# A change to a kernel

A Trainium2 kernel in raw Bass. Each change is traced through the code before it is run; then its result is given, and at the end why.

## The inputs

From the reference program:

~~~python
D_MODEL = 1024
BATCH = 1
SEQ = 1024
DEPTH = 2
DEC_BATCH = 8
DEC_SEQ = 1
PAST_LEN = 4096
PAGE_SIZE = 128
N_A_LAYERS = DEPTH // 2
N_B_LAYERS = DEPTH - N_A_LAYERS
HEAD_DIM = 64
A_GROUPS = ((128, 1), (512, 4), (2048, 16))
N_GROUPS = len(A_GROUPS)
A_HEADS = D_MODEL // (2 * HEAD_DIM)
B_HEADS = D_MODEL // HEAD_DIM
B_KV_HEADS = 2
B_WINDOW = 128
D_FF = 2816
CONV_W = 3
ROPE_THETA = 10000.0
EPS = 1e-6
BLOCK = 128
kernel_name = "yoco_dilated_swa_sink_convffn_step"
_drawn_inputs = setup_inputs
def setup_inputs(seed: int = 0) -> dict:
    key = jax.random.key(seed)
    ks = iter(jax.random.split(key, 40))
    def nrm(shape, scale):
        return scale * jax.random.normal(next(ks), shape, jnp.float32)
    def gain(shape):
        return 1.0 + 0.05 * jax.random.normal(next(ks), shape, jnp.float32)
    def a_cache(window):
        return nrm((N_A_LAYERS, DEC_BATCH, 2, min(window, PAST_LEN), A_HEADS, HEAD_DIM), 1.0)
    tap_bias = (jnp.arange(CONV_W) == CONV_W - 1).astype(jnp.float32)[None, :, None]
    return {
        "x_prompt": nrm((BATCH, SEQ, D_MODEL), 1.0),
        "x_sample": nrm((DEC_BATCH, DEC_SEQ, D_MODEL), 1.0),
        "cache_a_kv_w128": a_cache(A_GROUPS[0][0]),
        "cache_a_kv_w512": a_cache(A_GROUPS[1][0]),
        "cache_a_kv_w2048": a_cache(A_GROUPS[2][0]),
        "cache_b_kv": nrm((DEC_BATCH, 2, min(B_WINDOW, PAST_LEN), B_KV_HEADS, HEAD_DIM), 1.0),
        "state_ffn_conv": nrm((DEPTH, DEC_BATCH, CONV_W - 1, 2 * D_FF), 1.0),
        "attn_norm_g": gain((DEPTH, D_MODEL)),
        "ffn_norm_g": gain((DEPTH, D_MODEL)),
        "a_w_in": nrm((N_A_LAYERS, D_MODEL, 3 * N_GROUPS * A_HEADS * HEAD_DIM), D_MODEL ** -0.5),
        "a_q_norm_g": gain((N_A_LAYERS, N_GROUPS, HEAD_DIM)),
        "a_k_norm_g": gain((N_A_LAYERS, N_GROUPS, HEAD_DIM)),
        "a_w_out": nrm((N_A_LAYERS, A_HEADS * HEAD_DIM, D_MODEL), (A_HEADS * HEAD_DIM) ** -0.5),
        "b_kv_norm_g": gain((D_MODEL,)),
        "b_w_kv": nrm((D_MODEL, 2 * B_KV_HEADS * HEAD_DIM), D_MODEL ** -0.5),
        "b_k_norm_g": gain((HEAD_DIM,)),
        "b_w_q": nrm((N_B_LAYERS, D_MODEL, B_HEADS * HEAD_DIM), D_MODEL ** -0.5),
        "b_q_norm_g": gain((N_B_LAYERS, HEAD_DIM)),
        "b_sinks": nrm((N_B_LAYERS, B_HEADS), 1.0),
        "b_w_out": nrm((N_B_LAYERS, B_HEADS * HEAD_DIM, D_MODEL), (B_HEADS * HEAD_DIM) ** -0.5),
        "ffn_w_up": nrm((DEPTH, D_MODEL, 2 * D_FF), D_MODEL ** -0.5),
        "ffn_conv_w": nrm((DEPTH, CONV_W, 2 * D_FF), 0.3) + tap_bias,
        "ffn_conv_b": nrm((DEPTH, 2 * D_FF), 0.02),
        "ffn_w_down": nrm((DEPTH, D_FF, D_MODEL), D_FF ** -0.5),
    }
def setup_inputs(seed=0):
    import zlib
    import numpy as np
    out = dict(_drawn_inputs(seed))
    spreads = {}
    factors = {'a_q_norm_g': 7.068, 'b_q_norm_g': 8.0, 'b_sinks': 7.785}
    for name, (base, spread) in spreads.items():
        noise = np.random.default_rng([zlib.crc32(name.encode()), seed]).standard_normal(out[name].shape)
        drawn = base * np.exp(spread * noise) if base else spread * noise
        out[name] = __import__('jax').numpy.asarray(drawn.astype(out[name].dtype))
    for name, factor in factors.items():
        out[name] = (out[name] * factor).astype(out[name].dtype)
    return out
~~~

## The kernel

This version passes the check below. Parts that the changes do not touch are left out, as marked.

~~~python
from contextlib import ExitStack
import numpy as np
import concourse.bass as bass
from concourse import mybir
F32 = mybir.dt.float32
F32R = mybir.dt.float32r
BF16 = mybir.dt.bfloat16
ALU = mybir.AluOpType
ACT = mybir.ActivationFunctionType
AX_X = mybir.AxisListType.X
P = 128
D = 1024
KC = D // P
SEQ = 1024
NS = 8
T = SEQ + NS
NT = 3
TH = T // NT
HD = 64
# ... lines 20 to 26 left out
EPS = 1e-6
SCALE = HD ** -0.5
MASKED = -1e30
RING = 3
BODY = 6
A_CHUNKS = 36
NTILE = SEQ // P
U_QKV = RING
# ... lines 35 to 43 left out
C_ID, C_ONES, C_E64, C_E128, C_BLK, C_ROT = 0, 128, 256, 264, 272, 400
C_MASK = 528
C_COS, C_SIN = C_MASK + 7 * P, C_MASK + 7 * P + T
C_END = C_SIN + T
# ... lines 48 to 82 left out
def build(nc, a, outs):
    with ExitStack() as ctx:
        def sb(name, shape, dt=F32):
            return ctx.enter_context(nc.sbuf_tensor(name, shape, dt))
        def sem(name):
            return ctx.enter_context(nc.semaphore(name))
        hT = sb("hT", [P, KC, T])
        xh = sb("xh", [P, KC, T], F32R)
        xl = sb("xl", [P, KC, T], F32R)
        w_raw = sb("w_raw", [P, RING, 1024])
        w_hi = sb("w_hi", [P, RING, 1024], F32R)
        w_lo = sb("w_lo", [P, RING, 1024], F32R)
        f_hi = sb("f_hi", [P, 2, T], F32R)
        f_lo = sb("f_lo", [P, 2, T], F32R)
        cst = sb("cst", [P, C_BLK])
        head_ops = sb("head_ops", [P, 2, P], F32R)
        rope = sb("rope", [P, 2, T])
        masks = sb("masks", [P, 7 * P], BF16)
        sel = sb("sel", [16, NTILE, P])
        top = sb("top", [P, 1])
        rinv = sb("rinv", [P, T])
# ... lines 104 to 109 stand in the diff
        neg_sink = sb("neg_sink", [P, 2 * B_CHUNKS])
        sink_col = sb("sink_col", [P, 1])
        ARENA = 10824
        arena = sb("arena", [P, ARENA])
        acc = ctx.enter_context(nc.psum_tensor("acc", [P, 6, 512], F32))
        aux = ctx.enter_context(nc.psum_tensor("aux", [P, 2, 512], F32))
        ident = cst[:, C_ID:C_ID + P]
        ones = cst[:, C_ONES:C_ONES + P]
        blk, rot = head_ops[:, 0, :], head_ops[:, 1, :]
        def carve(*sizes):
            at, views = 0, []
            for s in sizes:
                views.append(arena[:, at:at + s])
                at += s
            assert at <= ARENA, at
            return views
        scratch = nc.dram_tensor("scratch", [46, P, T], F32).ap()
        stats = nc.dram_tensor("stats", [2, NG, 32, P], F32).ap()
# ... lines 128 to 134 stand in the diff
        conv_in = sem("conv_in")
        gains_set = sem("gains_set")
        tab_turned = sem("tab_turned")
        tab_set = sem("tab_set")
        w_landed = [sem(f"w_landed{i}") for i in range(RING)]
        hi_ready = sem("hi_ready")
        lo_ready = sem("lo_ready")
        w_used = sem("w_used")
        w_scaled = sem("w_scaled")
        n_sq = sem("n_sq")
        n_mm = sem("n_mm")
        n_stat = sem("n_stat")
        n_add = sem("n_add")
        n_x = sem("n_x")
        n_hi = sem("n_hi")
        n_lo = sem("n_lo")
        n_lo_odd = sem("n_lo_odd")
        third_full = sem("third_full")
# ... lines 153 to 241 left out
        WB = Window()
# ... lines 243 to 267 left out
        def load(sp, src, u0, m=0, i=0):
            slot, u, _ = unit_at(u0, m, i)
            sp.wait_ge(lo_ready, u - RING + 1)
            sp.dma_start(w_raw[:, slot, :].rearrange("p (k n) -> p k n", n=src.shape[-1]), src) \
                .then_inc(w_landed[slot], 16)
        def split_hi(act, u0, m=0, i=0):
            slot, u, use = unit_at(u0, m, i)
            if m == 0 and U_KV <= u0 < U_BOUT:
                act.wait_ge(w_scaled, u0 - U_KV + 1)
            else:
                act.wait_ge(w_landed[slot], 16 * use)
            act.wait_ge(w_used, u - RING + 1)
            act.copy(w_hi[:, slot, :], w_raw[:, slot, :]).then_inc(hi_ready, 1)
# ... lines 281 to 283 left out
        def split_lo(pool, u0, m=0, i=0):
            slot, u, _ = unit_at(u0, m, i)
            pool.wait_ge(hi_ready, u + 1)
            pool.tensor_tensor(w_lo[:, slot, :], w_raw[:, slot, :], w_hi[:, slot, :].bitcast(F32),
                               ALU.subtract).then_inc(lo_ready, 1)
        def scaled_units_pool(pool, u0, u1):
            for u in range(u0, u1):
                slot, _, use = unit_at(u)
                w = w_raw[:, slot, :].rearrange("p (k n) -> p k n", n=P)
                pool.wait_ge(w_landed[slot], 16 * use)
                pool.tensor_tensor(w, w, norm_g[:, 2 if u < U_BQ else 3, :].unsqueeze(2).to_broadcast([P, KC, P]),
                                   ALU.mult).then_inc(w_scaled, 1)
                split_lo(pool, u)
        def units_pool(pool, u0, u1):
            loops = (u1 - u0) // RING
            if loops:
                with pool.Fori(0, loops) as i:
                    for e in range(RING):
                        split_lo(pool, u0 + e, RING, i)
            for u in range(u0 + RING * loops, u1):
                split_lo(pool, u)
        def product(pe, out, whi, wlo, ahi, alo, first, last):
            pe.matmul(out, whi, ahi, start=first, stop=False)
            pe.matmul(out, whi, alo, start=False, stop=False)
            return pe.matmul(out, wlo, ahi, start=False, stop=last)
        def normed_product(pe, slot, n):
            w1 = w_hi[:, slot, :].rearrange("p (k n) -> p k n", n=P)
            w2 = w_lo[:, slot, :].rearrange("p (k n) -> p k n", n=P)
            for e, j in enumerate(split_rows(n)):
                wait_normed(pe, n, e)
                if e == STAT_AT and n in LATE:
                    norm_pe(pe, n)
                for t in range(NT):
                    mm = product(pe, acc_set(0)[:, t, :], w1[:, j, :], w2[:, j, :],
                                 xh[:, j, TH * t:TH * t + TH], xl[:, j, TH * t:TH * t + TH], e == 0, e == KC - 1)
# ... lines 319 to 325 stand in the diff
            k = split_rows(n)[e]
            if n == 1:
                act.wait_ge(h_added, k + 1)
                act.wait_ge(ZA.spread, STEPS_A)
                if k < 4:
                    act.wait_ge(w_used, U_FFN0)
            else:
                act.wait_ge(w_used, U_FFN1)
                act.wait_ge(h_added, ADDED["b"] + k + 1)
# ... lines 335 to 341 stand in the diff
            return x.rearrange("p (t n) -> p t n", n=TH)
        def acc_set(n):
            return acc[:, 3 * (n % 2):3 * (n % 2) + 3, 0:TH]
        def wcols(w, c, width=P):
            return w.rearrange("(k p) (c n) -> p k c n", p=P, n=width)[:, :, c, :]
        w_in = a["a_w_in"].rearrange("l k n -> (l k) n")
# ... lines 348 to 378 stand in the diff
                    [(36, 1, a["b_k_norm_g"]), (38, 8, a["b_q_norm_g"][0])]:
                sp.dma_start(head_rows[c0:c0 + n, :].rearrange("c (h d) -> c h d", h=2),
                             g.unsqueeze(0).unsqueeze(0).to_broadcast([n, 2, HD])).then_inc(tab_in, 16)
# ... lines 382 to 394 stand in the diff
                sp.dma_start(cw_stage[l][0:2 * FC, 3 * P:4 * P],
                             a["ffn_conv_b"][l].rearrange("(c f) -> c f", f=P)).then_inc(conv_in, 16)
                for t in range(2):
# ... lines 398 to 426 stand in the diff
                pe.wait_ge(tab_set, n - 1)
            if part == 0:
                for t in range(4):
                    mm = pe.transpose(aux[:, 0, 2 * FC * t:2 * FC * (t + 1)], cw_stage[l][0:2 * FC, P * t:P * t + P],
                                      ident[0:2 * FC, 0:2 * FC])
            else:
                if n >= 2:
                    pe.wait_ge(tab_set, n)
                for s in range(4):
                    q = 4 * (part - 1) + s
# ... lines 437 to 454 stand in the diff
            if part == 0:
                v.tensor_copy(cw[:, l, :, :], aux[:, 0, 0:8 * FC].rearrange("p (t c) -> p t c", t=4)).then_inc(tab_set, 1)
            else:
                v.tensor_copy(st_T[:, l, 4 * part - 4:4 * part, :],
# ... lines 459 to 469 stand in the diff
                    .then_inc(const_set, 1)
            v.memset(top[:], 3e38).then_inc(const_set, 1)
            v.tensor_scalar(neg_sink[:], neg_sink[:], -1.0, None, ALU.mult).then_inc(const_set, 1)
            v.wait_ge(gains_set, 2)
            v.tensor_scalar(sink_col[:], sink_col[:], 1.0 / SCALE, None, ALU.mult).then_inc(const_set, 1)
        CONSTS_SET = 8
# ... lines 476 to 484 stand in the diff
            for k in range(1, KC, 2):
# ... lines 486 to 492 stand in the diff
                act.wait_ge(n_add, 7 * STAT[n] + k - 2)
            act.activation(sq_sum if k == 0 else sq_n[k % 2], hT[:, k, :], ACT.Square).then_inc(n_sq, 1)
        def square_dve(v, n, k):
            v.wait_ge(n_sq, 8 * STAT[n] + k + 1)
            if k:
# ... lines 498 to 510 stand in the diff
            for t in range(NT):
# ... lines 512 to 527 stand in the diff
        FIRST_SPLIT = 29
        CH = 2
        CH_B = CH + A_CHUNKS
        Q_B = 24
        qg, sq_p, rr, ob0, ob1, t1b, t2b, lnb = carve(T, T, T, T, T, 2 * TH, 2 * TH, 2 * TH)
        outb = [ob0, ob1]
        sq_hi, qg_hi, sq_lo, qg_lo = f_hi[:, 0, :], f_hi[:, 1, :], f_lo[:, 0, :], f_lo[:, 1, :]
        def third(x, t):
            return x[:, TH * t:TH * t + TH]
        def counts_pe(pe):
            pe.sem_inc(w_used, RING)
            pe.sem_inc(third_full, 2 * CH)
        def counts_act(act):
            act.sem_inc(hi_ready, RING)
            act.sem_inc(acc_evac, 3 * CH)
        def proj_normed(pe, c, u0, n):
            pe.wait_ge(lo_ready, u0 + 1)
            pe.wait_ge(acc_evac, 3 * c - 3)
            for t, mm in enumerate(normed_product(pe, u0 % RING, n)):
                mm.then_inc(w_used if t == NT - 1 else third_full, 1)
        def proj_main(pe, c, k, u0, m, i, t):
            slot, u, _ = unit_at(u0, m, i)
            if t == 0:
                pe.wait_ge(lo_ready, u + 1)
                pe.wait_ge(acc_evac, 3 * c - 3)
            w1 = w_hi[:, slot, :].rearrange("p (k n) -> p k n", n=P)
            w2 = w_lo[:, slot, :].rearrange("p (k n) -> p k n", n=P)
# ... lines 555 to 557 left out
            mm.then_inc(w_used if t == NT - 1 else third_full, 1)
# ... lines 559 to 567 left out
        def proj_evac(act, c, k, u0, m, i, t, gain):
            _, u, _ = unit_at(u0, m, i)
            if t < NT - 1:
                act.wait_ge(third_full, 2 * c + t + 1)
            else:
                act.wait_ge(w_used, u + 1)
# ... lines 574 to 579 left out
            else:
                act.copy(third(qg, t), acc_set(k)[:, t, :]).then_inc(acc_evac, 1)
        def proj_stat(act, q, t):
# ... lines 583 to 585 left out
            act.activation(s, aux[:, 0, 0:TH], ACT.Ln, bias=eps[:], scale=1.0 / HD).then_inc(ln_done, 1)
            act.wait_ge(ln_done, 3 * q + t + 1)
            act.activation(third(rr, t), s, ACT.Exp, scale=-0.5).then_inc(r_ready, 1)
        def proj_split(v, c, q, t):
            n = 3 * q + t
            v.wait_ge(acc_evac, 3 * c + t + 1)
            v.tensor_copy(third(qg_hi, t), third(qg, t)).then_inc(qg_split, 1)
# ... lines 593 to 598 left out
        def proj_dve(v, c, k, q, t):
# ... lines 600 to 602 left out
            if q is None:
                v.tensor_copy(third(outb[k], t), third(qg, t)).then_inc(chunk_out, 1)
# ... lines 605 to 608 left out
            v.tensor_tensor(s1, third(qg, t), third(rope[:, 0, :], t), ALU.mult).then_inc(qk_step, 1)
            v.wait_ge(rot_ready, 3 * q + t + 1)
            v.tensor_tensor(s2, aux[:, 1, 0:TH], third(rope[:, 1, :], t), ALU.mult).then_inc(rot_used, 1)
# ... lines 612 to 616 left out
            v.tensor_tensor(third(outb[k], t), s1, third(rr, t), ALU.mult).then_inc(chunk_out, 1)
        def proj_a(eng, first, main, aux_of, aux_first):
            def step(one, other):
                for f in (other, one) if aux_first else (one, other):
                    f()
            first()
            with eng.Fori(0, 3) as i:
                for e in range(BODY):
                    for t in range(NT):
                        step(lambda: main(e + 1, BODY, i, t), lambda: aux_of(e, BODY, i, t))
            for n in range(3 * BODY + 1, A_CHUNKS):
                for t in range(NT):
                    step(lambda: main(n, 0, 0, t), lambda: aux_of(n - 1, 0, 0, t) if n <= 24 else None)
# ... lines 630 to 636 stand in the diff
            def main(n, m, i, t):
                if t == 0:
                    split_ahead(act, U_QKV + n, m, i)
                gain = None if m == 0 and n >= 24 else head_g[:, bass.ds(n + m * i, 1)] if m else head_g[:, n:n + 1]
                proj_evac(act, CH + n + m * i, n % 2, U_QKV + n, m, i, t, gain)
# ... lines 642 to 644 left out
            proj_a(act, lambda: [main(0, 0, 0, t) for t in range(NT)], main, lambda n, m, i, t: proj_stat(act, n + m * i, t), True)
        def proj_a_dve(v):
            for t in range(2):
                proj_split(v, CH, 0, t)
            with v.Fori(0, 24 // BODY - 1) as i:
                for e in range(BODY):
                    for t in range(NT):
                        proj_dve(v, CH + e + BODY * i, e % 2, e + BODY * i, t)
# ... lines 653 to 749 left out
        def out_main(pe, n, banks, u0, half, kcs, parts, done):
            slot, u, _ = unit_at(u0)
            pe.wait_ge(lo_ready, u + 1)
            w1 = w_hi[:, slot, :].rearrange("p (k n) -> p k n", k=kcs)
            w2 = w_lo[:, slot, :].rearrange("p (k n) -> p k n", k=kcs)
# ... lines 755 to 871 left out
        def up_pe(pe, unit, k, by_third=False):
            slot, u, _ = unit_at(*unit)
            pe.wait_ge(lo_ready, u + 1)
            w1 = w_hi[:, slot, :].rearrange("p (k n) -> p k n", n=P)
            w2 = w_lo[:, slot, :].rearrange("p (k n) -> p k n", n=P)
# ... lines 877 to 883 left out
        def ffn_turn_pe(pe, z):
# ... lines 885 to 896 left out
            pe.wait_ge(lo_ready, z.no(z.d0 + 1) + 1)
# ... lines 898 to 920 left out
            for n in range(early, KC):
                if n >= 2:
                    pe.wait_ge(h_added, z.added + n - 1)
                elif not z.last:
# ... lines 925 to 931 left out
                else:
                    m0.then_inc(w_used, 1)
                    m1.then_inc(w_used, 1)
        def ffn_pe(pe, l):
            u0 = [U_FFN0, U_FFN1][l]
# ... lines 937 to 943 stand in the diff
            pe.wait_ge(tail_set, 2 * l)
            for s in range(5):
                mm = pe.transpose(aux[0:4 * FC, s // 4, P * (s % 4):P * (s % 4) + P],
                                  u_tail[:, 2 * s:2 * s + 2, :].rearrange("p a c -> p (a c)"), ident)
            mm.then_inc(tail_turned, 1)
        def up_evac_act(act, z, o, which, k):
            act.wait_ge(w_used, z.no(o) + 1)
            act.wait_ge(conv_out, z.up + o - 1)
            act.copy(thirds(u_ext[which][:, 2:U1]), acc_set(k)).then_inc(up_evac, 1)
        def gate_act(act, z, e):
# ... lines 954 to 957 left out
            act.wait_ge(w_used, z.no(1))
# ... lines 959 to 961 left out
        def last_evac_act(act, z, t):
            if t < NT - 1:
                act.wait_ge(last_full, (NT - 1) * z.l + t + 1)
            else:
                act.wait_ge(w_used, z.no(3) + 1)
# ... lines 967 to 969 left out
        def last_hi_act(act, z, t):
            if t < NT - 1:
                act.wait_ge(once, steps(z.l, f"raw{t}"))
            else:
                act.wait_ge(f_raw, z.f + 2)
            act.copy(third(f_hi[:, 1, :], t), third(fbuf, t)).then_inc(last_act if t < NT - 1 else fhi_ready, 1)
        def last_half_act(act, z):
# ... lines 977 to 981 left out
            act.wait_ge(w_used, z.no(1))
# ... lines 983 to 1083 left out
        def last_lo_dve(v, z, t):
# ... lines 1085 to 1088 left out
            v.tensor_tensor(third(f_lo[:, 1, :], t), third(fbuf, t), third(f_hi[:, 1, :], t).bitcast(F32),
                            ALU.subtract).then_inc(once if t < NT - 1 else flo_ready, 1)
# ... lines 1091 to 1102 left out
        def ffn_turn_dve(v, z):
# ... lines 1104 to 1115 left out
            for n in range(KC):
                if n < KC - 1:
                    v.wait_ge(res_full, z.res + n + 1)
                else:
                    v.wait_ge(w_used, z.no(z.d0 + 1) + 1)
                add_to_h(v, n, k0 + n)
                if z.last and l == 0 and n:
                    square_dve(v, 2, n - 1)
            if not z.last:
                conv_dve(v, l, z.up + 4, GATE, g + 2, s, z.f + 2)
            elif l == 0:
                square_dve(v, 2, KC - 1)
        def ffn_dve(v, l):
# ... lines 1129 to 1135 stand in the diff
            v.wait_ge(tail_out, 16 * TAILS * l)
            v.tensor_copy(tail_sb[0:4 * FC, 0:512], aux[0:4 * FC, 0, :]).then_inc(tail_set, 1)
            v.tensor_copy(tail_sb[0:4 * FC, 512:640], aux[0:4 * FC, 1, 0:P]).then_inc(tail_set, 1)
        TAILS = 1 + NS
# ... lines 1140 to 1187 left out
        K_JOBS = ((-7, 0, 7, 1), (-2, 1, 4, 4), (2, 2, 0, 4), (4, 2, 4, 4))
        AHEAD = 5
        A_STEPS = A_UNITS + 10
        HALF = SEQ // 2
# ... lines 1192 to 1342 left out
        def attn_a_sp(sp):
            outs_g = [outs["a_w128_prompt"], outs["a_w512_prompt"], outs["a_w2048_prompt"]]
            for k in range(-AHEAD, A_STEPS):
# ... lines 1346 to 1360 left out
                for x in starting(k - 2):
                    i, g = divmod(x, NG)
                    wait_emptied(sp, ("v", x, 1))
                    for t in range(NTILE):
                        heads = a_vt[:, x % 2, t, :].rearrange("p (a d) -> p a d", d=HD)[:, 0:3:2, :]
# ... lines 1366 to 1405 left out
        def scores_a_pe(pe, u):
# ... lines 1407 to 1414 left out
            for _, _, qc, kc, c, w in tiles_a(u):
                for n, (q, key) in enumerate(((qh, kh), (ql, kh), (qh, kl))):
                    for h in range(2):
                        rows = slice(HD * h, HD * h + HD)
# ... lines 1419 to 1429 left out
        def key_rows_pe(pe, n):
            _, g, t0, cnt = K_JOBS[n % 4]
# ... lines 1432 to 1528 left out
        def mask_a_dve(v_, u, e):
# ... lines 1530 to 1538 left out
            tiles = tiles_a(u)
            per = len(tiles) // 2
            for _, t, _, _, c, w in tiles[per * e:per * e + per]:
                m0 = 4 * P if g == 2 else 2 * P * g + 2 * P - w
                mask = masks[:, m0:m0 + w]
                for h in range(2):
                    v_.tensor_tensor_reduce(a_s[:, u % 3, h, c:c + w], acc[:, 2 * (u % 2) + h, c:c + w], mask,
                                            scale=-SCALE, scalar=top[:], op0=ALU.add, op1=ALU.min,
                                            accum_out=stat_col(i, g, 0, h, t)).then_inc(DA.masked, 1)
# ... lines 1548 to 1887 left out
        def mask_b_dve(v_, u):
# ... lines 1889 to 1894 left out
            for e in range(2):
# ... lines 1896 to 1898 left out
                for h in range(2):
                    mask = masks[:, 5 * P + cols.start:5 * P + cols.stop]
                    v_.tensor_tensor_reduce(b_s[:, SLOT_B[v], e, h, cols],
                                            acc[:, 2 * (u % 2) + h, 2 * P * e + cols.start:2 * P * e + 2 * P], mask,
                                            scale=-SCALE, scalar=neg_sink[:, 2 * c + h:2 * c + h + 1],
# ... lines 1904 to 1934 left out
        def probs_out(eng, copy, u, e, done):
# ... lines 1936 to 1939 left out
            cols = key_cols(t)
            to, of = [x.rearrange("p (h c) -> p h c", h=2)[:, :, cols] for x in
# ... lines 1942 to 1950 left out
        def attn_b_act(act):
            act.wait_ge(WB.cleared, 1)
            value_halves_act(act, 0)
            for k in range(UNITS_B + 5):
# ... lines 1955 to 1960 left out
                for e in range(2):
                    if k < UNITS_B:
                        c, v, kv = unit_b(k)
                        c0 = key_cols(2 * v + e).start
                        for h in range(2):
                            act.wait_ge(WB.masked, 5 * k + 2 * e + h + 2)
                            x = b_s[:, SLOT_B[v], e, h, c0:2 * P + 1]
                            act.activation(x, x, ACT.Exp, bias=b_negm[:, v, e, h:h + 1], scale=-1.0,
                                           accum_out=b_den[:, v, e, h:h + 1]).then_inc(WB.exped, 1)
# ... lines 1970 to 2149 left out
        def sample_a_act(act):
# ... lines 2151 to 2159 left out
            act.activation(s_all[0:64, :], s_all[0:64, :], ACT.Exp, bias=s_red[0:64, 1:2], scale=SCALE,
                           accum_out=s_red[0:64, 2:3]).then_inc(ZA.act, 1)
# ... lines 2162 to 2265 left out
        def sample_b_act(act):
            act.wait_ge(ZB.step, 7)
            act.activation(b_all, b_all, ACT.Exp, bias=b_red[:, 1:2], scale=SCALE,
                           accum_out=b_red[:, 2:3]).then_inc(ZB.act, 1)
# ... lines 2270 to 2273 left out
        def rows_out_pe(pe):
            pe.wait_ge(h_added, ADDED[1] + KC * FFN_TURNS)
            for n in range(NTILE + 1):
                rows = P if n < NTILE else NS
# ... lines 2278 to 2283 left out
        def rows_out_dve(v):
            for n in range(NTILE + 1):
                rows = P if n < NTILE else NS
# ... lines 2287 to 2308 left out
        def _(sp):
# ... lines 2310 to 2325 left out
            for n in range(3, KC):
                load(sp, wcols(w_bout, n), U_BOUT + n)
# ... lines 2328 to 2337 left out
                sp.wait_ge(DA.k_out[x], 16 * 2 * A_PAIRS)
                sp.wait_ge(DA.v_out[x], 16 * 13 * A_PAIRS // 2)
            sp.wait_ge(copied, 16 * COPIES)
# ... lines 2341 to 2348 stand in the diff
            units_pool(pool, U_QKV + FIRST_SPLIT + 2, U_AOUT + 2)
            attn_a_pool(pool)
            units_pool(pool, U_AOUT + 2, U_KV)
            scaled_units_pool(pool, U_KV, U_KV + 2)
            norm_pool(pool, 2)
            scaled_units_pool(pool, U_KV + 2, U_BOUT)
            units_pool(pool, U_BOUT, U_BOUT + 2)
            attn_b_pool(pool)
            units_pool(pool, U_BOUT + 2, U_END)
        @block.scalar
# ... lines 2359 to 2370 stand in the diff
            aout_act(act)
            ffn_act(act, 0)
            norm_act(act, 2)
# ... lines 2374 to 2378 left out
            ffn_act(act, 1)
        @block.vector
        def _(v):
# ... lines 2382 to 2390 stand in the diff
            attn_a_dve(v, A_TAIL, A_STEPS)
            sample_a_dve(v)
            aout_dve(v)
            ffn_dve(v, 0)
            norm_dve(v, 2)
# ... lines 2396 to 2398 left out
            bout_dve(v)
            ffn_dve(v, 1)
            rows_out_dve(v)
# ... lines 2402 to 2410 stand in the diff
            attn_a_pe(pe, A_TAIL, A_STEPS)
            sample_a_pe(pe)
            aout_pe(pe)
            ffn_pe(pe, 0)
# ... lines 2415 to 2424 left out
OUTPUTS = [
    ("y_prompt", (1, SEQ, D)), ("y_sample", (NS, 1, D)),
# ... lines 2427 to 2447 left out
~~~

## The check

Each version is built for the chip and then run in the instruction-level simulator with its race detector on. The run must end, and the outputs must be finite and agree with the reference within bounds. A version can fail by a data race, a semaphore race, a deadlock, NaN or inf, wrong values, a read of memory that it has not written, or a refusal by the build. The simulator fills memory that was never written with NaN and refuses most reads of bytes that still belong to an earlier tile.

## Change 1, to the kernel above

~~~diff
--- before.py
+++ after.py
@@ -104,6 +104,7 @@
         norm_g = sb("norm_g", [P, 5, KC])
         head_g = sb("head_g", [P, 46])
         eps = sb("eps", [P, 1])
+        row_r = sb("row_r", [P, NTILE + 1])
         cw = sb("cw", [P, 2, 4, 2 * FC])
         st_T = sb("st_T", [P, 2, NS, 4 * FC])
         u_tail = sb("u_tail", [P, 10, 2 * FC])
@@ -128,7 +129,7 @@
         ident_in = sem("ident_in")
         const_in = sem("const_in")
         const_set = sem("const_set")
-        x_in = [sem(f"x_in{i}") for i in range(4)]
+        x_in = [sem(f"x_in{i}") for i in range(3)]
         x_turned = sem("x_turned")
         h_set = sem("h_set")
         tab_in = sem("tab_in")
@@ -319,7 +320,9 @@
                     if e == KC - 1:
                         yield mm
         LATE, STAT_AT = (1, 4), 6
-        NX = {0: 0, 2: 1}
+        ROWS_HI, ROWS_STAT = 3 * KC, 17
+        def stat_count(n, j):
+            return ROWS_STAT + 2 * STAT[n] + j
         def split_rows(n):
             return [4, 5, 6, 7, 0, 1, 2, 3] if n == 1 else range(KC)
         def split_hi_act(act, n, e):
@@ -335,7 +338,7 @@
             act.activation(xh[:, k, :], hT[:, k, :], ACT.Copy, scale=norm_g[:, n, k:k + 1]).then_inc(n_hi, 1)
         def split_lo_dve(v, n, e):
             k = split_rows(n)[e]
-            v.wait_ge(n_hi, 8 * STAT[n] + e + 1)
+            v.wait_ge(n_hi, ROWS_HI + 8 * STAT[n] + e + 1)
             v.scalar_tensor_tensor(xl[:, k, :], hT[:, k, :], norm_g[:, n, k:k + 1], xh[:, k, :].bitcast(F32),
                                    ALU.mult, ALU.subtract).then_inc((n_lo, n_lo_odd)[e % 2], 1)
         def thirds(x):
@@ -348,31 +351,43 @@
         w_aout = a["a_w_out"].rearrange("l k n -> (l k) n")
         w_q = a["b_w_q"].rearrange("l k n -> (l k) n")
         w_bout = a["b_w_out"].rearrange("l k n -> (l k) n")
-        XS = 4
-        x_stage = carve(*[1024] * XS)
+        x_stage = carve(*[1024] * (NTILE + 1))
         y_stage = x_stage[0:2]
         conv_stage = carve(7 * T, 512, 512, 1024, 1024)[1:]
         cw_stage, st_stage = conv_stage[0:2], conv_stage[2:4]
         xp = a["x_prompt"].rearrange("b s d -> (b s) d")
         xsm = a["x_sample"].rearrange("b s d -> (b s) d")
+        ROW_GROUPS = ((0, 1, 2), (3, 4, 5), (6, 7, 8))
+        row_slots = [st_T[:].rearrange("p l s c -> p (l s c)")[:, 0:D], rinv[:, 0:D], rope[:, 0, 0:D], rope[:, 1, 0:D],
+                     w_raw[:, 2, :]]
+        row_squares = w_lo[:, 2, :]
+        def row_count(n):
+            return P if n < NTILE else NS
+        def tokens_of(g):
+            return slice(3 * P * g, min(3 * P * g + 3 * P, T))
         def rows_in_sp(sp):
             sp.dma_start(cst[:], a["consts"][:, 0:C_BLK]).then_inc(ident_in, 16)
-            for n in range(NTILE + 1):
-                if n >= XS:
-                    sp.wait_ge(x_turned, n - XS + 1)
-                if n < NTILE:
-                    sp.dma_start(x_stage[n % XS], xp[P * n:P * n + P, :]).then_inc(x_in[n % XS], 16)
-                else:
-                    sp.dma_start(x_stage[n % XS][0:NS], xsm).then_inc(x_in[n % XS], 16)
-                if n == XS - 1:
-                    gains_sp(sp)
-            for u in range(U_QKV, U_QKV + 3):
-                load(sp, wcols(w_in, u - U_QKV), u)
-        def gains_sp(sp):
+            for g, tiles in enumerate(ROW_GROUPS):
+                for n in tiles:
+                    sp.dma_start(x_stage[n][0:row_count(n)], xp[P * n:P * n + P, :] if n < NTILE else xsm) \
+                        .then_inc(x_in[g], 16)
+                if g == 0:
+                    norm_gains_sp(sp)
+                    load(sp, wcols(w_in, 0), U_QKV)
+            load(sp, wcols(w_in, 1), U_QKV + 1)
+            gains_sp(sp)
+            wait_row_turned(sp, ("normed", 1, KC - 1))
+            load(sp, wcols(w_in, 2), U_QKV + 2)
+            wait_row_turned(sp, ("normed", 2, KC - 1))
+            sp.dma_start(rope[:], a["consts"][:, C_COS:C_END].rearrange("p (a t) -> p a t", a=2)) \
+                .then_inc(const_in, 16)
+        def norm_gains_sp(sp):
             gains = [a["attn_norm_g"][0], a["ffn_norm_g"][0], a["b_kv_norm_g"], a["attn_norm_g"][1],
                      a["ffn_norm_g"][1]]
             for n, g in enumerate(gains):
-                sp.dma_start(norm_rows[KC * n:KC * n + KC, :], g.rearrange("(k p) -> k p", p=P)).then_inc(tab_in, 16)
+                sp.dma_start(norm_rows[KC * n:KC * n + KC, :], g.rearrange("(k p) -> k p", p=P)).then_inc(conv_in, 16)
+        def gains_sp(sp):
+            sp.dma_start(op_stage, a["consts"][:, C_BLK:C_MASK]).then_inc(ident_in, 16)
             sp.wait_ge(once, 1)
             for c0, n, g in [(4 * e, 4, a["a_q_norm_g"][0, e]) for e in range(NG)] + \
                     [(12 + 4 * e, 4, a["a_k_norm_g"][0, e]) for e in range(NG)] + \
@@ -382,13 +397,9 @@
             sp.dma_start(neg_sink[:], a["b_sinks"][0].unsqueeze(0).to_broadcast([P, 2 * B_CHUNKS])).then_inc(const_in, 16)
             sp.dma_start(sink_col[:], a["b_sinks"][0].unsqueeze(1).to_broadcast([16, NS]).unsqueeze(2)) \
                 .then_inc(const_in, 16)
-            sp.dma_start(rope[:], a["consts"][:, C_COS:C_END].rearrange("p (a t) -> p a t", a=2)) \
-                .then_inc(const_in, 16)
             sp.dma_start(mask_stage, a["consts"][:, C_MASK:C_COS]).then_inc(const_in, 16)
-            sp.dma_start(op_stage, a["consts"][:, C_BLK:C_MASK]).then_inc(const_in, 16)
         def conv_tables_sp(sp):
-            wait_normed(sp, 0, KC - 2)
-            wait_normed(sp, 0, KC - 1)
+            sp.wait_ge(const_set, CONSTS_SET)
             for l in range(2):
                 sp.dma_start(cw_stage[l][0:2 * FC, 0:3 * P].rearrange("c (t f) -> c t f", t=3),
                              a["ffn_conv_w"][l].rearrange("t (c f) -> c t f", f=P)).then_inc(conv_in, 16)
@@ -398,29 +409,81 @@
                     sp.dma_start(st_stage[l][2 * FC * t:2 * FC * (t + 1), :].rearrange("c (s f) -> c s f", f=P),
                                  a["state_ffn_conv"][l, :, t, :].rearrange("s (c f) -> c s f", f=P)) \
                         .then_inc(conv_in, 16)
-        CONSTS_IN = 16 * 5
-        GAINS_IN = 16 * (5 + 8)
-        mask_stage, op_stage = arena[:, 6144:6144 + 7 * P], arena[:, 7430:7430 + 2 * P]
-        head_rows, norm_rows = arena[0:46, 7168:7296], arena[0:5 * KC, 7296:7424]
+        NORM_GAINS_IN = 16 * 5
+        CONSTS_IN = 16 * 4
+        GAINS_IN = 16 * 8
+        mask_stage, op_stage, head_rows, norm_rows = carve((NTILE + 1) * 1024, 7 * P, 2 * P, P, P)[1:]
+        head_rows, norm_rows = head_rows[0:46], norm_rows[0:5 * KC]
+        ROW_JOBS = [("gains", 0, 0)] + [("raw", 0, c) for c in range(4)] + [("normed", 0, c) for c in range(KC)] + \
+            [("raw", 0, c) for c in range(4, KC)] + [("normed", 1, c) for c in range(KC)] + \
+            [("raw", 1, c) for c in range(KC)] + [("normed", 2, c) for c in range(KC)] + \
+            [("raw", 2, c) for c in range(KC)] + [("heads", 0, 0)]
+        row_banks = [acc[:, 3, :], acc[:, 4, :], acc[:, 5, :], aux[:, 0, :], aux[:, 1, :]]
+        row_job = {job: n for n, job in enumerate(ROW_JOBS)}
+        def row_bank(job):
+            return row_banks[row_job[job] % len(row_banks)]
+        def wait_row_turned(eng, job):
+            eng.wait_ge(x_turned, row_job[job] + 1)
+        def wait_row_emptied(eng, job):
+            what, g, c = job
+            if what == "raw":
+                eng.wait_ge(h_set, KC * g + c + 1)
+            elif what == "normed":
+                eng.wait_ge(n_lo, KC * g + c + 1)
+            else:
+                eng.wait_ge(gains_set, 1 if what == "gains" else 2)
+        def turn_rows_pe(pe, job):
+            what, g, c = job
+            n = row_job[job]
+            if n >= len(row_banks):
+                wait_row_emptied(pe, ROW_JOBS[n - len(row_banks)])
+            if what == "gains":
+                pe.wait_ge(conv_in, NORM_GAINS_IN)
+                pe.transpose(row_bank(job)[:, 0:5 * KC], norm_rows, ident[0:5 * KC, 0:5 * KC]).then_inc(x_turned, 1)
+                return
+            if what == "heads":
+                pe.wait_ge(tab_in, GAINS_IN)
+                pe.transpose(row_bank(job)[:, 0:46], head_rows, ident[0:46, 0:46]).then_inc(x_turned, 1)
+                return
+            if what == "raw":
+                pe.wait_ge(x_in[g], 16 * 3)
+            else:
+                pe.wait_ge(n_x, 3 * g + 3)
+            for e, t in enumerate(ROW_GROUPS[g]):
+                rows = row_count(t)
+                of = x_stage[t] if what == "raw" else row_slots[t % 5]
+                mm = pe.transpose(row_bank(job)[:, P * e:P * e + rows], of[0:rows, P * c:P * c + P],
+                                  ident[0:rows, 0:rows])
+            mm.then_inc(x_turned, 1)
+        def first_unit_pe(pe, t, k):
+            slot = U_QKV % RING
+            w1 = w_hi[:, slot, :].rearrange("p (k n) -> p k n", n=P)
+            w2 = w_lo[:, slot, :].rearrange("p (k n) -> p k n", n=P)
+            pe.wait_ge(n_lo, KC * t + k + 1)
+            return product(pe, acc_set(0)[:, t, :], w1[:, k, :], w2[:, k, :], third(xh[:, k, :], t),
+                           third(xl[:, k, :], t), k == 0, k == KC - 1)
         def rows_in_pe(pe):
             pe.wait_ge(ident_in, 16)
-            for n in range(NTILE + 1):
-                pe.wait_ge(x_in[n % XS], 16 * (n // XS + 1))
-                if n >= 3:
-                    pe.wait_ge(h_set, 2 * (n - 3) + 2)
-                rows = P if n < NTILE else NS
+            turn_rows_pe(pe, ("gains", 0, 0))
+            for c in range(4):
+                turn_rows_pe(pe, ("raw", 0, c))
+            for g in range(3):
                 for c in range(KC):
-                    mm = pe.transpose(acc[:, (2 * n + c // 4) % 6, P * (c % 4):P * (c % 4) + rows],
-                                      x_stage[n % XS][0:rows, P * c:P * c + P], ident[0:rows, 0:rows])
-                mm.then_inc(x_turned, 1)
-            pe.wait_ge(tab_in, GAINS_IN)
-            pe.transpose(aux[:, 1, 0:46], head_rows, ident[0:46, 0:46])
-            pe.transpose(aux[:, 1, 64:64 + 5 * KC], norm_rows, ident[0:5 * KC, 0:5 * KC]) \
-                .then_inc(x_turned, 1)
+                    turn_rows_pe(pe, ("normed", g, c))
+                if g == 0:
+                    pe.wait_ge(lo_ready, U_QKV + 1)
+                for k in range(KC):
+                    if g:
+                        turn_rows_pe(pe, ("raw", g, k))
+                    elif k < 4:
+                        turn_rows_pe(pe, ("raw", 0, 4 + k))
+                    mm = first_unit_pe(pe, g, k)
+                mm.then_inc(w_used if g == NT - 1 else third_full, 1)
+            turn_rows_pe(pe, ("heads", 0, 0))
         def conv_tables_pe(pe, n):
             l, part = divmod(n, 3)
             if n == 0:
-                pe.wait_ge(conv_in, 16 * 2 * 4)
+                pe.wait_ge(conv_in, NORM_GAINS_IN + 16 * 2 * 4)
                 pe.wait_ge(ln_done, 3 * Q_B)
                 pe.wait_ge(rot_used, 3 * Q_B)
             if n >= 2:
@@ -437,18 +500,89 @@
                     mm = pe.transpose(aux[:, 1, 4 * FC * s:4 * FC * (s + 1)],
                                       st_stage[l][0:4 * FC, P * q:P * q + P], ident[0:4 * FC, 0:4 * FC])
             mm.then_inc(tab_turned, 1)
+        def scale_rows(eng, t):
+            g = t // 3
+            rows = row_count(t)
+            eng.wait_ge(x_in[g], 16 * 3)
+            eng.wait_ge(n_stat, (5, 10, 17)[g])
+            if t >= 5:
+                wait_row_turned(eng, ("normed", (t - 5) // 3, KC - 1))
+            if eng.engine == mybir.EngineType.Pool:
+                eng.wait_ge(n_x, 3 * g)
+            eng.tensor_scalar(row_slots[t % 5][0:rows], x_stage[t][0:rows], row_r[0:rows, t:t + 1], None, ALU.mult) \
+                .then_inc(n_x, 1)
+        def raw_rows_dve(v, g, c):
+            job = ("raw", g, c)
+            cols = tokens_of(g)
+            wait_row_turned(v, job)
+            v.tensor_copy(hT[:, c, cols], row_bank(job)[:, 0:cols.stop - cols.start]).then_inc(h_set, 1)
+        def normed_rows_dve(v, g, c):
+            job = ("normed", g, c)
+            cols = tokens_of(g)
+            v.wait_ge(n_hi, KC * g + c + 1)
+            v.scalar_tensor_tensor(xl[:, c, cols], row_bank(job)[:, 0:cols.stop - cols.start], norm_g[:, 0, c:c + 1],
+                                   xh[:, c, cols].bitcast(F32), ALU.mult, ALU.subtract).then_inc(n_lo, 1)
+        def normed_rows_act(act, g, c):
+            job = ("normed", g, c)
+            cols = tokens_of(g)
+            wait_row_turned(act, job)
+            if g == c == 0:
+                act.wait_ge(gains_set, 1)
+            act.activation(xh[:, c, cols], row_bank(job)[:, 0:cols.stop - cols.start], ACT.Copy,
+                           scale=norm_g[:, 0, c:c + 1]).then_inc(n_hi, 1)
+        def row_stats_act(act, g):
+            done = 5 * g
+            if g == 0:
+                act.wait_ge(const_set, 1)
+            act.wait_ge(x_in[g], 16 * 3)
+            for t0, t1 in ((6, 8), (8, 9)) if g == 2 else ((3 * g, 3 * g + 3),):
+                rows = row_count(t0)
+                for t in range(t0, t1):
+                    act.activation(row_squares[0:rows], x_stage[t][0:rows], ACT.Square,
+                                   accum_out=row_r[0:rows, t:t + 1]).then_inc(n_stat, 1)
+                done += t1 - t0
+                r = row_r[0:rows, t0:t1]
+                act.wait_ge(n_stat, done)
+                act.activation(r, r, ACT.Ln, bias=eps[0:rows], scale=1.0 / D).then_inc(n_stat, 1)
+                act.wait_ge(n_stat, done + 1)
+                act.activation(r, r, ACT.Exp, scale=-0.5).then_inc(n_stat, 1)
+                done += 2
+        def rows_in_act(act):
+            row_stats_act(act, 0)
+            split_hi(act, U_QKV)
+            row_stats_act(act, 1)
+            for c in range(KC):
+                normed_rows_act(act, 0, c)
+            row_stats_act(act, 2)
+            for c in range(KC):
+                normed_rows_act(act, 1, c)
+            split_hi(act, U_QKV + 1)
+            for c in range(KC):
+                normed_rows_act(act, 2, c)
+        def rows_in_pool(pool):
+            split_lo(pool, U_QKV)
+            for t in (3, 6, 7):
+                scale_rows(pool, t)
+            split_lo(pool, U_QKV + 1)
         def rows_in_dve(v):
+            v.memset(eps[:], EPS).then_inc(const_set, 1)
             v.memset(head_rows, 1.0).then_inc(once, 1)
-            for n in range(NTILE + 1):
-                v.wait_ge(x_turned, n + 1)
-                rows = P if n < NTILE else NS
-                for b in range(2):
-                    v.tensor_copy(hT[:, 4 * b:4 * b + 4, P * n:P * n + rows],
-                                  acc[:, (2 * n + b) % 6, :].rearrange("p (c n) -> p c n", n=P)[:, :, 0:rows]) \
-                        .then_inc(h_set, 1)
-            v.wait_ge(x_turned, NTILE + 2)
-            v.tensor_copy(head_g[:], aux[:, 1, 0:46]).then_inc(gains_set, 1)
-            v.tensor_copy(norm_g[:].rearrange("p n k -> p (n k)"), aux[:, 1, 64:64 + 5 * KC]).then_inc(gains_set, 1)
+            wait_row_turned(v, ("gains", 0, 0))
+            v.tensor_copy(norm_g[:].rearrange("p n k -> p (n k)"), row_bank(("gains", 0, 0))[:, 0:5 * KC]) \
+                .then_inc(gains_set, 1)
+            for c in range(4):
+                raw_rows_dve(v, 0, c)
+            for t in range(3):
+                scale_rows(v, t)
+            for g in range(3):
+                for c in range(KC):
+                    normed_rows_dve(v, g, c)
+                for t in ((4, 5), (8,), ())[g]:
+                    scale_rows(v, t)
+                for c in range(0 if g else 4, KC):
+                    raw_rows_dve(v, g, c)
+            wait_row_turned(v, ("heads", 0, 0))
+            v.tensor_copy(head_g[:], row_bank(("heads", 0, 0))[:, 0:46]).then_inc(gains_set, 1)
         def conv_tables_dve(v, n):
             l, part = divmod(n, 3)
             v.wait_ge(tab_turned, n + 1)
@@ -459,11 +593,10 @@
                               aux[:, 1, 0:16 * FC].rearrange("p (s c) -> p s c", s=4)) \
                     .then_inc(tab_set, 1)
         def consts_dve(v):
-            v.memset(eps[:], EPS).then_inc(const_set, 1)
-            v.wait_ge(ident_in, 16)
+            v.wait_ge(ident_in, 16 * 2)
+            v.tensor_copy(head_ops[:].rearrange("p a n -> p (a n)"), op_stage).then_inc(const_set, 1)
             v.wait_ge(const_in, CONSTS_IN)
             v.tensor_copy(masks[:], mask_stage).then_inc(const_set, 1)
-            v.tensor_copy(head_ops[:].rearrange("p a n -> p (a n)"), op_stage).then_inc(const_set, 1)
             for h in range(2):
                 v.tensor_copy(sel[:, :, HD * h:HD * h + HD],
                               ident[0:16, 8 * h:8 * h + 8].unsqueeze(2).to_broadcast([16, NTILE, HD])) \
@@ -476,9 +609,9 @@
         XF = 3
         xf_n = carve(7 * T, *[T] * XF)[1:]
         def wait_normed(eng, n, k):
-            eng.wait_ge((n_lo, n_lo_odd)[k % 2], KC // 2 * STAT[n] + k // 2 + 1)
+            eng.wait_ge((n_lo, n_lo_odd)[k % 2], (ROWS_HI, 0)[k % 2] + KC // 2 * STAT[n] + k // 2 + 1)
         def norm_lo(eng, n, k):
-            eng.wait_ge(n_hi, 8 * STAT[n] + k + 1)
+            eng.wait_ge(n_hi, ROWS_HI + 8 * STAT[n] + k + 1)
             eng.tensor_tensor(xl[:, k, :], xf_n[k % XF], xh[:, k, :].bitcast(F32), ALU.subtract) \
                 .then_inc((n_lo, n_lo_odd)[k % 2], 1)
         def norm_pool(pool, n):
@@ -486,7 +619,7 @@
                 norm_lo(pool, n, k)
         sq_n0, sq_n1, sq_sum = carve(7000, T, T, T)[1:]
         sq_n = [sq_n0, sq_n1]
-        STAT = {0: 0, 1: 1, 2: 2, 4: 3}
+        STAT = {1: 0, 2: 1, 4: 2}
         def square_act(act, n, k, ready):
             ready(act)
             if k > 1:
@@ -498,13 +631,12 @@
                 v.wait_ge(n_add, 7 * STAT[n] + k - 1)
                 v.tensor_tensor(sq_sum, sq_sum, sq_n[k % 2], ALU.add).then_inc(n_add, 1)
         def norm_act(act, n):
-            if n in STAT:
-                act.wait_ge(n_mm, STAT[n] + 1)
-                act.activation(thirds(rinv[:]), acc_set(n in LATE), ACT.Ln, bias=eps[:], scale=1.0 / D).then_inc(n_stat, 1)
-                act.wait_ge(n_stat, 2 * STAT[n] + 1)
-                act.activation(rinv[:], rinv[:], ACT.Exp, scale=-0.5).then_inc(n_stat, 1)
+            act.wait_ge(n_mm, STAT[n] + 1)
+            act.activation(thirds(rinv[:]), acc_set(n in LATE), ACT.Ln, bias=eps[:], scale=1.0 / D).then_inc(n_stat, 1)
+            act.wait_ge(n_stat, stat_count(n, 1))
+            act.activation(rinv[:], rinv[:], ACT.Exp, scale=-0.5).then_inc(n_stat, 1)
             for k in range(KC if n not in LATE else 0):
-                act.wait_ge(n_x, 8 * NX[n] + k + 1)
+                act.wait_ge(n_x, NTILE + 1 + k + 1)
                 act.copy(xh[:, k, :], xf_n[k % XF]).then_inc(n_hi, 1)
         def norm_pe(pe, n):
             pe.wait_ge(n_add, 7 * STAT[n] + 7)
@@ -512,16 +644,11 @@
                 mm = pe.matmul(acc_set(n in LATE)[:, t, :], ones, sq_sum[:, TH * t:TH * t + TH], start=True, stop=True)
             mm.then_inc(n_mm, 1)
         def norm_dve(v, n):
-            if n in STAT:
-                v.wait_ge(n_stat, 2 * STAT[n] + 2)
+            v.wait_ge(n_stat, stat_count(n, 2))
             for k in range(KC):
                 if k >= XF:
                     wait_normed(v, n, k - XF)
-                if n == 0:
-                    v.scalar_tensor_tensor(xf_n[k % XF], hT[:, k, :], norm_g[:, n, k:k + 1], rinv[:],
-                                           ALU.mult, ALU.mult).then_inc(n_x, 1)
-                else:
-                    v.tensor_tensor(xf_n[k % XF], hT[:, k, :], rinv[:], ALU.mult).then_inc(n_x, 1)
+                v.tensor_tensor(xf_n[k % XF], hT[:, k, :], rinv[:], ALU.mult).then_inc(n_x, 1)
                 if k % 2:
                     norm_lo(v, n, k - 1)
         CONV_AT = 27
@@ -630,7 +757,7 @@
                 if CONV_AT <= n < CONV_AT + 6 and not aux_first:
                     conv_tables_pe(eng, n - CONV_AT)
         def proj_a_pe(pe):
-            proj_a(pe, lambda: proj_normed(pe, CH, U_QKV, 0),
+            proj_a(pe, lambda: rows_in_pe(pe),
                    lambda n, m, i, t: proj_main(pe, CH + n + m * i, n % 2, U_QKV + n, m, i, t),
                    lambda n, m, i, t: proj_aux(pe, CH + n + m * i, n + m * i, t), False)
         def proj_a_act(act):
@@ -937,7 +1064,7 @@
             pe.wait_ge(lo_ready, u0 + 1)
             *_, mm = normed_product(pe, u0 % RING, 1 + 3 * l)
             mm.then_inc(w_used, 1)
-            pe.wait_ge(n_stat, 2 * STAT[1 + 3 * l] + 1)
+            pe.wait_ge(n_stat, stat_count(1 + 3 * l, 1))
             turns(pe, l, ffn_turn_pe)
             pe.wait_ge(conv_out, UPS * (l + 1))
             pe.wait_ge(once, steps(l, "tail"))
@@ -1129,7 +1256,7 @@
             for n in range(2):
                 v.memset(u_ext[n][:, 0:2], 0.0).then_inc(once, 1)
             v.wait_ge(once, steps(l, "set"))
-            v.wait_ge(n_stat, 2 * STAT[1 + 3 * l] + 2)
+            v.wait_ge(n_stat, stat_count(1 + 3 * l, 2))
             conv_dve(v, l, UPS * l, GATE, 0, TURN_STEPS * FFN_TURNS * l, 2 * FFN_TURNS * l)
             turns(v, l, ffn_turn_dve)
             v.wait_ge(tail_turned, l + 1)
@@ -2341,8 +2468,7 @@
         @block.gpsimd
         def _(pool):
             pool.sem_inc(lo_ready, RING)
-            units_pool(pool, U_QKV, U_QKV + 2)
-            norm_pool(pool, 0)
+            rows_in_pool(pool)
             units_pool(pool, U_QKV + 2, U_QKV + FIRST_SPLIT + 2)
             split_a_lo(pool, 0, "k")
             split_a_lo(pool, 0, "q")
@@ -2359,12 +2485,8 @@
         def _(act):
             act.preload_act_table_set("natural_log_exp_and_others")
             counts_act(act)
-            split_hi(act, U_QKV)
-            split_hi(act, U_QKV + 1)
+            rows_in_act(act)
             act.wait_ge(const_set, CONSTS_SET)
-            for k in range(KC):
-                square_act(act, 0, k, lambda e: e.wait_ge(h_set, 2 * (NTILE + 1)))
-            norm_act(act, 0)
             proj_a_act(act)
             attn_a_act(act)
             sample_a_act(act)
@@ -2382,9 +2504,6 @@
             v.sem_inc(chunk_out, 3 * CH)
             rows_in_dve(v)
             consts_dve(v)
-            for k in range(KC):
-                square_dve(v, 0, k)
-            norm_dve(v, 0)
             proj_a_dve(v)
             attn_a_dve(v, 0, A_TAIL)
             sample_first_dve(v)
@@ -2402,9 +2521,6 @@
         @block.tensor
         def _(pe):
             counts_pe(pe)
-            rows_in_pe(pe)
-            pe.wait_ge(const_set, CONSTS_SET)
-            norm_pe(pe, 0)
             proj_a_pe(pe)
             attn_a_pe(pe, -1, A_TAIL)
             sample_first_pe(pe)
~~~

### Trace

1. Hunks in order.
- `row_r` [P,9] is added in SBUF, and `x_in` shrinks to 3 semaphores.
- `NX` is replaced by `ROWS_HI = 24`, `ROWS_STAT = 17` and `stat_count`; `split_lo_dve` waits with offset 24.
- Row loading: 9 x_stage slots, `row_slots` borrowed from `st_T`, `rinv`, `rope` and `w_raw[2]`, `row_squares` in `w_lo[2]`. Gains go through `conv_in`, `op_stage` through `ident_in`.
- `conv_tables_sp` waits for `const_set`.
- PE `ROW_JOBS` rotate over 5 banks (acc 3..5, aux 0..1); `first_unit_pe` fills acc 0..2.
- Row functions for ACT, Pool and DVE are added; `consts_dve` is reordered.
- `wait_normed`, `STAT` and the norm functions are renumbered; the old norm 0 is removed from every engine.

2. Arena space. `carve(9*1024, 896, 256, 128, 128)` sums to 9216+1408 = 10624, within 10824. `row_r` adds 36 bytes per partition. `conv_stage` starts at 7*1032 = 7224 and runs to 10296, overlapping x_stage[7], x_stage[8] and the first 184 columns of `mask_stage` (9216..10112 against 9272..10296). It also covers part of `op_stage` (10112..10368). `conv_tables_sp` waits `const_set >= 8`, so the mask and op copies are done. The count of 8 is: eps, op, masks, then the sel and remaining increments, with eps merely moved. x_stage[7] and [8] are last read by group 2's raw transposes and by Pool and DVE scaling; `consts_dve` runs after `rows_in_dve`, which waits for the `heads` transpose, the last PE job. Closed.

3. ROW_JOBS order on PE against the list. List: gains 0, raw0 c0-3 at 1-4, normed0 at 5-12, raw0 c4-7 at 13-16, normed1 at 17-24, raw1 at 25-32, normed2 at 33-40, raw2 at 41-48, heads at 49. `rows_in_pe` issues gains, raw 0-3, normed0, raw 4-7, normed1, raw1, normed2, raw2, heads. The order equals the list, so `x_turned` counts agree.

4. Bank emptying. Job n waits for job n-5. Job 5 (normed0 c0) waits for gains: `gains_set >= 1`. Job 6 waits for raw0 c0: `h_set >= 1`. Job 10 waits for normed0 c0: `n_lo >= 1`; ACT also read that bank, but `n_lo` follows `n_hi`. Job 13 waits for normed0 c3, `n_lo` 4. Job 49 waits for job 44 (raw2 c3), `h_set` 20. In `h_set`, raw(g,c) has count 8g+c+1, and DVE issues raw0 0-3, then 4-7, then g=1, then g=2, so the counts match.

5. Who increments `n_lo` and `n_hi`? Row work adds 24 to each. Later norms put even k on `n_lo` and odd on `n_lo_odd`; `wait_normed` adds 24 only for even k. For n=1, STAT 0, k=0: `n_lo >= 25`, right. For n=2, STAT 1: `24+4+1`. `norm_lo` waits `n_hi >= 24+8*STAT+k+1`. ACT's n=2 hi copies follow 24+8 from n=1. Right.

6. `n_stat`. Group 0: 3 squares, Ln, Exp = 5. Group 1: to 10. Group 2 begins at 10: tiles 6 and 7 give 12, Ln 13, Exp 14, then tile 8 gives 15, Ln 16, Exp 17. `done = 5*g` = 10, and waits run 12, 13, then 15, 16. `scale_rows` thresholds (5,10,17) and ROWS_STAT 17 agree. `stat_count(n,1)` = 18 for n=1. Right.

7. `n_x`. Nine scalings: DVE t=0,1,2, then 4,5, then 8; Pool t=3,6,7. Can Pool's t=3 increment count toward PE's wait of 3 for group 0? Pool waits `n_x >= 3*g` = 3 for t=3, so no. Can DVE's t=4,5 arrive before group 0's are done? They follow on DVE's in-order queue. The wait for group 1 is 6: t=3,4,5. Could t=8 (DVE) or t=6 (Pool) supply a count for it? Pool's t=6 waits 6. DVE's t=8 does not wait on `n_x`, but it stands after `normed_rows_dve(1,*)`, whose `n_hi` follows PE's normed1, which already waited for 6. So t=8 cannot precede. At 9, all three are in. Norm 2's wait is `9+k+1`: right. On DVE t=4,5 issue after normed0, so `n_x` was 3 already.

8. Row slots. t=5 uses slot 0, t=6 slot 1, t=7 slot 2, t=8 slot 3. t>=5 waits for normed((t-5)//3 = 0 for 5,6,7; 1 for 8) c7. t=8 overwrites slot 3 (rope[1]) read by group 1, with normed1 turned. t=5 waits for normed0's job 12. t=3 and t=4 go to rope[1] and `w_raw[2]` for the first time. Who else uses these? `rope` is loaded by SP after normed2 c7: group 2 uses slots 1, 2, 3, and 3 is rope[1]; the wait covers it. `w_raw[2]` is loaded after normed1 c7, its last reader (t=4). `rinv` and `st_T` are used later. `w_raw[2]`: unit U_QKV+2 has slot (3+2)%3 = 2. Unit U_QKV+1 has slot 1. Right.
`st_T` per partition: 2*8*4*FC = 2*8*88 = 1408 with FC = 22, at least 1024. Merging `l s c` is contiguous.

9. `row_squares = w_lo[:,2,:]` has dtype F32R and is used as ACT output at three groups; repeated writes by the same engine to the same area have no wait between. Does the race detector object to same-engine write-after-write? ACT is described as strict FIFO; the scratch is never read, and earlier norm code uses waits only for read-after-write. Pool's first write to w_lo[2] is unit U_QKV+2, behind `hi_ready`, which ACT increments later. Within ACT, rows 0:128 are written again by the next Square; that in-order completion of writes on one engine covers it is only guessed from the Trainium skill's strict-FIFO queue statement.

10. Ln in place over `r` waits for the squares: `n_stat >= done`. `eps` is waited through `const_set >= 1`, and the eps memset is DVE's first increment. Good. The zero-rows case: row 8..127 of tile 8 are untouched because of `rows`.

11. Deadlock check on `lo_ready`. Pool starts with `sem_inc(lo_ready, RING)`, 3. `split_lo(U_QKV)` waits `hi_ready >= 4`; ACT adds 3, then `split_hi` after group 0's stats. `load` waits `lo_ready >= u-2` = 1 for unit 3. PE waits `lo_ready >= 4`. ACT `split_hi(U_QKV+1)` waits `w_used >= 4-3+1 = 2`; counts_pe gives 3. Pool scales t=3 (needs `n_stat` 10, `n_x` 3), t=6 (normed0 turned, `n_stat` 17, `n_x` 6), t=7, then split U_QKV+1.
ACT reaches `row_stats_act(2)` after normed0, which needs PE normed0, needing `n_x` 3 from DVE. No cycle: DVE's t=0..2 follow raw0 0-3 and need `n_stat` 5. DVE then does normed0, t=4,5 (normed0 turned), raw0 4-7.
PE after normed0 waits `lo_ready` 4 and, with k<4, does raw 4+k then `first_unit_pe`. Job 13 needs `n_lo` 4; job 17 (normed1 c0) needs normed0 c7, and `n_x` 6: t=3 Pool, t=4,5 DVE before raw0 4-7. Job 18 needs raw0 c4. Fine. Raw1 (25) needs job 20, raw0 c7. DVE's normed1 needs `n_hi` from ACT after `row_stats_act(2)`, which needs only `x_in[2]`. DVE t=8 waits `n_stat` 17. Normed2 needs `n_x` 9, with Pool at 6 and 7 and DVE at 8: no dependence on PE beyond normed1 c7. PE raw1 c0..7 between: job 30 needs raw1 c0, issued by DVE after t=8. No cycle.

12. SP: does `gains_sp` block? It waits `once >= 1`, the second instruction of `rows_in_dve`. `wait_row_turned(normed 1 c7)` waits on 25 turns; unit U_QKV+1 is loaded before that. `head_rows` is first memset by DVE; the gains overwrite all or part. `norm_rows` DMAs all 40 rows on `conv_in`, waited as 80. `conv_in` later 80+128. The conv loads come after `const_set` 8, and PE's wait of 80 must have passed by then through the heads path. Good.

13. `const_in`: neg_sink, sink_col, masks, rope give 4; `ident_in` is cst then op_stage. PE waits `ident_in >= 16` while a second DMA of op_stage can also add 16s to that semaphore.
Can op_stage's increments meet PE's wait for 16 before cst lands? op_stage is issued in `gains_sp` after `load(U_QKV+1)` and all x loads, with no wait on `cst`. The `lo_ready` waits there are 1 and 2, satisfied by Pool's initial 3. So both DMAs are in flight on `ident_in`, and PE's `wait_ge(ident_in, 16)` is met by partial completions of either. The Trainium skill's DMA page says two DMAs in flight sharing one semaphore let a wait for the first pass early, and that completion is not FIFO per issuing engine.

14. Is that shape already tolerated elsewhere? `x_in[g]` collects three DMAs but is waited at the full 48; `conv_in` at 80 is the full sum before any further increment is issued; `const_in` is waited at the full 64; `tab_in` at 128. `ident_in` was waited at 16 with a single DMA before, so the partial wait is new. Does some line order PE's wait before op_stage's issue? SP's only wait on others before it is Pool's initial `sem_inc`; `once` is waited after op_stage. None orders it. PE's wait is at its very start, so in time cst normally completes while op_stage is much later in the queue; the detector, however, judges order and not timing.

15. Remaining places. `conv_tables_pe` uses aux banks at n>=27, after the heads job emptied through CONSTS_SET. PE no longer waits `const_set` before `proj_aux`; its operands `head_ops` and aux banks need that. `proj_aux` depends on DVE's `qg_split`, produced after `consts_dve` on DVE's in-order queue, with ACT also past CONSTS_SET. Acc 3..5 are written by unit 1 under `acc_evac >= 3*3-3 = 6`, met by the initial 6 alone; their last row readers are raw2 jobs. Jobs 45..48 use banks 0..3, 49 bank 4 (aux 1). PE issues unit 1 after heads, which waits only job 44 emptied. Raw2 c4,c5,c6 (jobs 45,46,47) lie in acc 3,4,5, read by DVE. Does unit 1 wait for them? `proj_main(1)` waits `lo_ready` and `acc_evac` in the printed lines; neither follows `h_set` 21..23. `lo_ready` 5 comes from Pool after ACT's split of unit 1, before normed2. So unit 1's matmul into acc 3 is unordered with DVE's copy of raw2 c4: heads waits only `h_set >= 20`. Three lines of `proj_main` are left out, but they sit between weight views and the final increment, as product code.

16. This second fault is a PSUM race: `raw_rows_dve(2,4)` reads acc[:,3,:] while unit 1 thirds write acc[:,3,0:344]. DVE's copy for c4 starts once job 45 turns. PE then issues job 46..48, each with three transposes, first-unit products of nine matmuls, and heads, which waits `tab_in`. In between, `first_unit_pe(2,k)` waits only `n_lo >= 16+k+1`, up to 24, and DVE does all normed2 before any raw2. So no order reaches `h_set` 21. The columns in aux 0's c7 are equally open.

17. Ranking. The `ident_in` wait is first at run time and unordered on every schedule; its two increments come from one SP queue, but that queue does not order completion. The PSUM race on acc 3 comes later and is likewise unordered by any printed line. The forecast is a failure, most likely the semaphore race on `ident_in`, with the data race on acc 3 as the next candidate.

Verdict before the run: it fails with a semaphore race (chance of passing: 14 in 100).

### Result

The version failed with a semaphore race.

~~~text
SemaphoreRace: SP (I-71) increments semaphore 100:ident_in from 16 to 32 and is not ordered after PE (I-8200)'s wait for it >= 16, which can be met by SP (I-52) (incremented it to 16) and also by this update: on hardware the wait may pass after either.
~~~

## Why change 1 failed

Another version passed the same check. Against the failing version (the hunks that bear on the fault; 2 others are left out):

~~~diff
--- before.py
+++ after.py
@@ -387,7 +388,7 @@
             for n, g in enumerate(gains):
                 sp.dma_start(norm_rows[KC * n:KC * n + KC, :], g.rearrange("(k p) -> k p", p=P)).then_inc(conv_in, 16)
         def gains_sp(sp):
-            sp.dma_start(op_stage, a["consts"][:, C_BLK:C_MASK]).then_inc(ident_in, 16)
+            sp.dma_start(op_stage, a["consts"][:, C_BLK:C_MASK]).then_inc(tab_in, 16)
             sp.wait_ge(once, 1)
             for c0, n, g in [(4 * e, 4, a["a_q_norm_g"][0, e]) for e in range(NG)] + \
                     [(12 + 4 * e, 4, a["a_k_norm_g"][0, e]) for e in range(NG)] + \
@@ -411,7 +412,7 @@
                         .then_inc(conv_in, 16)
         NORM_GAINS_IN = 16 * 5
         CONSTS_IN = 16 * 4
-        GAINS_IN = 16 * 8
+        GAINS_IN = 16 * 9
         mask_stage, op_stage, head_rows, norm_rows = carve((NTILE + 1) * 1024, 7 * P, 2 * P, P, P)[1:]
         head_rows, norm_rows = head_rows[0:46], norm_rows[0:5 * KC]
         ROW_JOBS = [("gains", 0, 0)] + [("raw", 0, c) for c in range(4)] + [("normed", 0, c) for c in range(KC)] + \
@@ -480,6 +481,7 @@
                     mm = first_unit_pe(pe, g, k)
                 mm.then_inc(w_used if g == NT - 1 else third_full, 1)
             turn_rows_pe(pe, ("heads", 0, 0))
+            pe.wait_ge(h_set, 3 * KC)
         def conv_tables_pe(pe, n):
             l, part = divmod(n, 3)
             if n == 0:
@@ -593,7 +597,7 @@
                               aux[:, 1, 0:16 * FC].rearrange("p (s c) -> p s c", s=4)) \
                     .then_inc(tab_set, 1)
         def consts_dve(v):
-            v.wait_ge(ident_in, 16 * 2)
+            v.wait_ge(tab_in, GAINS_IN)
             v.tensor_copy(head_ops[:].rearrange("p a n -> p (a n)"), op_stage).then_inc(const_set, 1)
             v.wait_ge(const_in, CONSTS_IN)
             v.tensor_copy(masks[:], mask_stage).then_inc(const_set, 1)
~~~

The message names `ident_in`: SP (I-71) raises it from 16 to 32 and is not ordered after PE (I-8200)'s wait for 16, which SP (I-52) was meant to meet. Likely I-52 is the `cst` load opening `rows_in_sp`, I-71 the `op_stage` load that the change put in `gains_sp` with `.then_inc(ident_in, 16)`, and I-8200 the `pe.wait_ge(ident_in, 16)` at the top of `rows_in_pe`.

Before issuing `op_stage`, SP waits only on `lo_ready` for 1 and 2, met by Pool's initial `sem_inc` of 3; nothing waits for PE. Previously `op_stage` counted on `const_in`, so the one `cst` load met the wait for 16.

The deciding rule is in the message: an increment that could meet a wait must be ordered after it, or after the increments that the wait counted; SP waits for neither PE nor the `cst` load. The Trainium skill's DMA page adds that each SDMA engine posts its own +1 and that a wait can pass on a mix of two transfers' increments.

The repair counts `op_stage` on `tab_in`, raises `GAINS_IN` to `16 * 9` (eight gain loads plus one) and has `consts_dve` wait for the full 144. That is a cure: `ident_in` has one load again.

On a chip the version was not run.

The trace in hindsight. Step 13 decided it. Step 2: "the first 184 columns of `mask_stage`" is false: all 896 lie under `conv_stage`; 184 is its overlap with `op_stage`. Step 11: "job 20, raw0 c7" is false: job 20 is normed1 c3, raw0 c7 job 16; no cycle follows. Step 16: "products of nine matmuls" is short: four products of three, twelve, follow job 45. Its "aux 0's c7 are equally open" contradicts step 15, which puts `proj_aux` behind DVE's `qg_split`.

Step 1's "Gains go through `conv_in`" holds only for the norm gains; the head gains stay on `tab_in`. Step 9 rested on guessed completion order, and its "earlier norm code uses waits only for read-after-write" is false: `norm_dve` calls `wait_normed(v, n, k - XF)` before it overwrites `xf_n[k % XF]`. Step 15 leaned on left-out `proj_main` lines. Its second fault, acc 3, is not run alone; the passing version lacks it, since `pe.wait_ge(h_set, 3 * KC)` orders PE after all 24 copies. The result settles only `ident_in`.

To carry over. When a change moves a DMA's completion onto a semaphore that already has a wait for a smaller total, check that something orders the new DMA's issue after that wait, or after the completion of the DMAs that the wait counted; otherwise wait for the full sum or count it on another semaphore.
